# A change to a kernel

A Trainium2 kernel in raw Bass. Each change is traced through the code before it is run; then its result is given, and at the end why.

## The inputs

From the reference program:

~~~python
D_MODEL = 1024
BATCH = 1
SEQ = 256
DEPTH = 2
HEAD_DIM = 64
N_SB_HEADS = 12
SB_WIDTH = N_SB_HEADS * HEAD_DIM
N_MEM_HEADS = 4
MEM_WIDTH = N_MEM_HEADS * HEAD_DIM
MEM_TOKENS = 256
MIX_WIDTH = SB_WIDTH + MEM_WIDTH
POOL_WINDOWS = (2, 4, 8, 16)
N_POOL_GROUPS = len(POOL_WINDOWS)
POOL_WIDTH = SB_WIDTH
POOL_GROUP = POOL_WIDTH // N_POOL_GROUPS
D_FF = -(-8 * D_MODEL // (3 * 256)) * 256
SB_BLOCK = 128
N_A_LAYERS = DEPTH // 2
N_B_LAYERS = DEPTH - N_A_LAYERS
EPS = 1e-6
DEPTH_2 = 1
PLE_DIM = 256
RMS_EPS = 1e-6
A_HEAD_DIM = 64
A_HEADS = D_MODEL // 128
A_WIDTH = A_HEADS * A_HEAD_DIM
MOBA_BLOCK = 256
MOBA_TOPK = 3
Q_CHUNK = 16
REL_BUCKETS = 32
REL_MAX_EXACT = REL_BUCKETS // 2
REL_MAX_DIST = 128
B_HEAD_DIM = 64
B_HEADS = D_MODEL // 128
B_WIDTH = B_HEADS * B_HEAD_DIM
DECAY_RANK = 64
ICLR_RANK = 64
GN_EPS = 64e-5
A_COLS = 4 * A_WIDTH
RW_COLS = 4 * B_WIDTH + DECAY_RANK + ICLR_RANK
IN_COLS = A_COLS + RW_COLS + 2 * D_MODEL
_drawn_inputs = setup_inputs
def setup_inputs(seed=0):
    out = dict(first_inputs(seed))
    for name, value in second_inputs(seed + 1).items():
        if name != "x":
            out[name + "_2"] = value
    return out
def setup_inputs(seed=0):
    import zlib
    import numpy as np
    out = dict(_drawn_inputs(seed))
    spreads = {}
    factors = {'mem_norm': 8.0,
     'b_norm_mix': 6.059,
     'k_k_2': 13.474,
     'ln_x_b_2': 4.283,
     'kv_norm': 3.185,
     'b_norm_ffn': 4.811}
    for name, (base, spread) in spreads.items():
        noise = np.random.default_rng([zlib.crc32(name.encode()), seed]).standard_normal(out[name].shape)
        drawn = base * np.exp(spread * noise) if base else spread * noise
        out[name] = __import__('jax').numpy.asarray(drawn.astype(out[name].dtype))
    for name, factor in factors.items():
        out[name] = (out[name] * factor).astype(out[name].dtype)
    return out
~~~

## The kernel

This version passes the check below. Parts that the changes do not touch are left out, as marked.

~~~python
from contextlib import ExitStack
import numpy as np
import concourse.bass as bass
from concourse import mybir
from concourse.alu_op_type import AluOpType as ALU
ACT = mybir.ActivationFunctionType
F32 = mybir.dt.float32
F32R = mybir.dt.float32r
AX_X = mybir.AxisListType.X
P = 128
D = 1024
T = 256
KD = D // P
HALF = 64
NSB = 12
# ... lines 16 to 18 left out
EPS = 1e-6
# ... lines 20 to 32 left out
N_DN = 2 * KD
# ... lines 34 to 51 left out
U_OUT2 = U_PB + 2
U_EUP = U_OUT2 + 4
U_EGATE = U_EUP + 1
# ... lines 55 to 60 stand in the diff
    g = u
    for u0 in (U_DNA, U_DNB):
        g -= max(0, min(u - u0, N_DN)) - max(0, min(u - u0, N_DN)) // 2
    g += 3 * max(0, min(u - U_EUP, 1)) + max(0, min(u - U_PA, 4))
    return g
# ... lines 66 to 73 left out
N_VEC = _at
# ... lines 75 to 98 left out
def program(nc, io, out):
    ctx = ExitStack()
    with ctx:
        def sem(name):
            return ctx.enter_context(nc.semaphore(name))
# ... lines 104 to 113 left out
        vec = sb("vec", [P, N_VEC])
        gfp = sb("gfp", [P, KD])
        fnsq = sb("fnsq", [P, KD])
        RS = sb("RS", [P, 2, T])
        RSC = sb("RSC", [P, 2, 2])
        RV = sb("RV", [P, T + 2])
        ACC = sb("ACC", [P, 2, T])
        SQT = sb("SQT", [P, 2, T])
        ident = sb("ident", [P, P])
        ones = sb("ones", [P, P])
# ... lines 124 to 145 left out
        GU = sb("GU", [P, 2, 2, T], F32, block1)
# ... lines 147 to 154 left out
        SA = sb("SA", [P, 6, PADW], F32, layer_a)
        SB = sb("SB", [P, 6, PADW], F32, layer_a)
# ... lines 157 to 174 left out
        C = sb("C", [P, 17, T + 1], F32, block2)
        AI = sb("AI", [P, 4, T], F32, block2)
        KK = sb("KK", [P, 4, T], F32, block2)
        BON = sb("BON", [P, 4, T], F32, block2)
        SGT = sb("SGT", [P, 16, T], F32, block2)
# ... lines 180 to 227 left out
        front = ctx.enter_context(nc.psum_tensor("ps01", [P, 2, 512], F32))
        ps = [front[:, 0, :], front[:, 1, :]]
        ps += [ctx.enter_context(nc.psum_tensor(f"ps{i}", [P, 512], F32)) for i in range(2, 6)]
        both = ctx.enter_context(nc.psum_tensor("ps67", [P, 2, 512], F32))
        ps += [both[:, 0, :], both[:, 1, :]]
        PROJ, STAT, LOG, TRA, OUTP = ps[0:2], ps[2], ps[3:5], ps[5], ps[6:8]
# ... lines 234 to 238 left out
        unit_done = sem("unit_done")
        evac_done = sem("evac_done")
# ... lines 241 to 248 left out
        sq_done, stat_done, rv_done, rs_done = sem("sq_done"), sem("stat_done"), sem("rv_done"), sem("rs_done")
# ... lines 250 to 278 left out
        state_done, inverse_done, gn_sq, gn_rv, gn_rs = (sem("state_done"), sem("inverse_done"), sem("gn_sq"),
                                                         sem("gn_rv"), sem("gn_rs"))
# ... lines 281 to 286 stand in the diff
        table = nc.dram_tensor("bias_table", (8, 2 * T), F32).ap()
        block = ctx.enter_context(nc.Block())
        def need(eng, semaphore, count):
            if not isinstance(count, int) or count > 0:
                eng.wait_ge(semaphore, count)
# ... lines 292 to 301 left out
        def width(u):
            return DN_TILES * P if U_DNA <= u < U_DNA + N_DN or U_DNB <= u < U_DNB + N_DN else UNIT
# ... lines 304 to 325 left out
        for h in range(NSB):
            ahead = h % 2 == 1 and h + 1 < NSB
# ... lines 328 to 470 left out
        def _(pe):
# ... lines 472 to 474 left out
            def bank_free(g):
                if not isinstance(g, int) or g >= 2:
                    pe.wait_ge(evac_done, g - 1)
# ... lines 478 to 503 left out
            def tokens(u, s, g, gp, rh, rl, k0=0, between=None):
# ... lines 505 to 519 left out
                last.then_inc(unit_done, 1)
# ... lines 521 to 530 left out
            def stats_both():
                pe.wait_ge(sq_done, 32)
                pe.wait_ge(rv_done, 5)
# ... lines 534 to 537 left out
                last.then_inc(stat_done, 1)
            def stats(n, cols):
                if n == 6:
                    pe.wait_ge(plain_done, 1)
                    pe.wait_ge(rv_done, 6)
                    nc.tensor.matmul(STAT[:, 0:T], ones[:, :], ACC[:, 0, :], start=True, stop=True,
                                     skip_group_check=True).then_inc(stat_done, 1)
                    return
                need(pe, rv_done, n)
                if n < 2:
                    pe.wait_ge(sums_done, n + 1)
                    last = nc.tensor.matmul(STAT[:, 0:T], ones[:, :], ACC[:, n, :], start=True, stop=True,
                                            skip_group_check=True)
                    if n == 0:
                        for i in range(2):
                            last = nc.tensor.matmul(STAT[:, T + i:T + i + 1], ACC[:, 0, i * P:(i + 1) * P], ones[:, 0:1],
# ... lines 554 to 567 stand in the diff
                            last = nc.tensor.matmul(STAT[:, T + i:T + i + 1], ACC[:, b, i * P:(i + 1) * P], ones[:, 0:1],
                                                    start=False, stop=(b == 1), skip_group_check=True)
                last.then_inc(stat_done, 1)
            def simple(rh, rl, k0, ready, kind=channels):
                def unit(u):
                    g = first_group(u)
# ... lines 574 to 578 left out
            def unit_mv(u):
# ... lines 580 to 594 left out
            def half(u, n):
                g = first_group(u)
                if n == 0:
                    bank_free(g)
                dst = PROJ[g % 2][:, n * T:(n + 1) * T]
                if u in V_UNITS:
                    for k in range(KD):
                        if n == 0 and k % 4 == 0:
                            half_ready(u, k // 4)
                        xh, xl = (r[:, k, n * P:(n + 1) * P] for r in (XH, XL))
                        wh, wl = (w[:, u % 4, k * T:(k + 1) * T] for w in (hi, lo))
                        nc.tensor.matmul(dst, xh, wh, start=(n == 0 and k == 0), stop=False, skip_group_check=True)
                        nc.tensor.matmul(dst, xh, wl, start=False, stop=False, skip_group_check=True)
                        last = nc.tensor.matmul(dst, xl, wh, start=False, stop=(k == KD - 1), skip_group_check=True)
                else:
                    half_ready(u, n)
                    for k in range(KD):
                        c = slice((n * KD + k) * P, (n * KD + k + 1) * P)
                        last = product(dst, hi[:, u % 4, c], lo[:, u % 4, c], HH[:, 8 + k, :], HL[:, 8 + k, :],
                                       n == 0 and k == 0, k == KD - 1)
                if n == 1:
                    last.then_inc(unit_done, 1)
            def out_part(j, m, n0, n1):
# ... lines 618 to 630 left out
                if m == 1 and n1 == 8:
                    last.then_inc(unit_done, 1)
            def gu(u0):
                layer = 0 if u0 == U_GUA else 1
                g0 = first_group(u0)
                ready = from_x(8 + 16 * layer)
                def unit(u, s):
# ... lines 638 to 646 left out
                    last.then_inc(unit_done, 1)
                unit(u0, u0 % 4)
                stats(2 + 2 * layer, False)
                over_units(pe, u0 + 1, N_GU - 1, unit)
# ... lines 651 to 665 stand in the diff
                        if k == 0:
                            half_ready(u, 0)
                        if k == 6:
                            half_ready(u, 1)
                        c = slice(k * P, (k + 1) * P)
                        t = h * DN_TILES + k
                        last = wide_product(DOWN[turn], hi[:, s, c], lo[:, s, c], H2[:, :, t, :],
                                            h == 0 and k == 0, h == 1 and k == DN_TILES - 1)
# ... lines 674 to 683 stand in the diff
                layer, h = divmod(g, 4)
                q = HALF * (h % 2)
                return (QM[q:q + HALF, h // 2, :], MK[q:q + HALF, layer, h // 2, :],
                        lambda sj: MV[:, layer, sj, h * HALF:(h + 1) * HALF], q)
            def logits(g):
                if g % 2:
                    return
                pe.wait_ge(evac_done, first_group(U_IN) + 1)
# ... lines 692 to 694 left out
                for i in range(2):
                    for n in (g, g + 1):
                        Q, K, _, _ = operands(n)
# ... lines 698 to 700 left out
            def turn(g):
# ... lines 702 to 720 left out
            def grouped(b):
# ... lines 722 to 724 left out
                src = {0: SA, 1: SB, 2: SA, 3: SB}
# ... lines 726 to 748 left out
            def blogits(g):
# ... lines 750 to 755 left out
                for i in range(2):
                    for n in both:
                        Q, K, _, _ = operands(n)
# ... lines 759 to 778 left out
            def sbz(h):
# ... lines 780 to 786 left out
                for own in (True, False):
                    for n in (h, h + 1):
                        q = HALF * (n % 2)
                        Q, K = QT[q:q + HALF, n // 2, :], KT[q:q + HALF, n // 2, :]
                        if own:
                            nc.tensor.matmul(z_bank(n)[:, 0:P], K[:, P:T], Q[:, P:T], start=True, stop=False,
                                             skip_group_check=True)
                        else:
                            nc.tensor.matmul(z_bank(n)[:, P:3 * P], K[:, 0:P], Q, start=False, stop=False,
                                             skip_group_check=True)
                for n in (h, h + 1):
                    nc.tensor.matmul(z_bank(n)[:, 0:2 * P], unit[:, :], notbefore[:, :], start=False, stop=False,
                                     skip_group_check=True).then_inc(sb_z, 1)
# ... lines 800 to 822 left out
            def keep_busy(n):
                for _ in range(n):
                    nc.tensor.matmul(STAT[:, 0:P], ones[:, :], ones[:, :], start=True, stop=True, skip_group_check=True)
# ... lines 826 to 1084 left out
            def chunks(g):
# ... lines 1086 to 1098 left out
                for ctl in range(2):
                    for hh in range(2):
                        even, odd = rows_of(0), rows_of(1)
# ... lines 1102 to 1133 left out
            def state(g):
# ... lines 1135 to 1147 left out
            def yt(g):
# ... lines 1149 to 1165 left out
            def gn(g):
# ... lines 1167 to 1171 left out
            def gn2(g):
                pe.wait_ge(gn_sq, g + 1)
                token_sums(GN, YQ, 2)
            def gn3(g):
                pe.wait_ge(gn_rs, g + 1)
                to_channels((GN,))
            def pair_of(u0, groups, ready):
                for k0, k1 in groups:
                    for u in (u0, u0 + 1):
                        g = first_group(u)
                        for m in range(2):
# ... lines 1183 to 1186 left out
                            for k in range(k0, k1):
                                ready(k)
                                c = slice((m * KD + k) * P, (m * KD + k + 1) * P)
                                last = product(PROJ[g % 2][:, m * T:(m + 1) * T], hi[:, u % 4, c], lo[:, u % 4, c],
                                               XH[:, k, :], XL[:, k, :], m == 0 and k == 0, k == KD - 1)
                        if k1 == KD:
# ... lines 1193 to 1198 stand in the diff
                    pe.wait_ge(ph_ready, 2)
                half_ready(U_EUP, j // 2)
                rows(U_EUP, first_group(U_EUP) + j, 4 * j, 2, PH, PL).then_inc(part_done if j < 3 else unit_done, 1)
            def unit_pb(u):
                g = first_group(u)
# ... lines 1204 to 1211 left out
                last.then_inc(unit_done, 1)
            def unit_out2(u):
                if u > U_OUT2 + 1:
# ... lines 1215 to 1222 stand in the diff
                elif u == U_EGATE + 3:
                    g = first_group(u)
                    bank_free(g)
                    for m in range(2):
# ... lines 1227 to 1231 left out
                        last.then_inc(half_out if m == 0 else unit_done, 1)
            run({
# ... lines 1234 to 1243 left out
                "logits": logits, "turn": turn, "pv": pv, "grouped": grouped,
                "half": half, "out_part": out_part, "blogits": blogits, "bturn": bturn, "bpv": bpv, "sbz": sbz, "sbcum": sbcum, "sbpv": sbpv,
# ... lines 1246 to 1252 stand in the diff
            def split_hi(u, s, n):
                h = n // 2 if n == UNIT else 6 * P
                if isinstance(u, int) and u == 1:
                    act.wait_ge(one_in, 16)
                elif isinstance(u, int):
# ... lines 1258 to 1268 left out
            def loop_units(u0, n, body):
                if n >= 8:
                    with act.Fori(0, n // 4) as i:
                        for j in range(4):
                            ahead = u0 + j + AHEAD
# ... lines 1274 to 1282 left out
            def ahead(u):
                if U_OUTA <= u < N_UNITS - AHEAD:
                    split_hi(u + AHEAD, (u + AHEAD) % 4, width(u + AHEAD))
# ... lines 1286 to 1288 left out
            def rstd(n, cols):
                act.wait_ge(rv_done, n + 1)
                last = nc.scalar.activation(RS[:, n % 2, :], RV[:, 0:T], ACT.Sqrt)
                if cols:
                    last = nc.scalar.activation(RSC[:, n % 2, :], RV[:, T:T + 2], ACT.Sqrt)
                last.then_inc(rs_done, 1)
            act.dma_start(vec[:, :], io["vec"]).then_inc(vecs_in, 16)
            def mem_in_():
# ... lines 1297 to 1301 left out
                def tiles(k0, k1):
                    for k in range(k0, k1):
                        split_tile(HH[:, 8 + k, :], MEM[:, k, :], vec[:, VEC["mem_norm"] + k:VEC["mem_norm"] + k + 1], eh_ready)
# ... lines 1305 to 1318 left out
            def mem_sum():
                nc.scalar.activation(SQ8[:, 0:4, :], MEM[:, 0:4, :], ACT.Square).then_inc(squared, 1)
            def x_square():
                act.wait_ge(sums_done, 1)
                nc.scalar.activation(SQ8[:, :, :], X[:, :, :], ACT.Square).then_inc(squared, 1)
            def unit_mv(u):
# ... lines 1325 to 1349 left out
            def gu(u0):
                layer = 0 if u0 == U_GUA else 1
                m0 = N_GU * layer
                def lower_terms(u, s):
                    act.wait_ge(unit_done, u + 1)
# ... lines 1355 to 1360 left out
                def hidden(u, s):
# ... lines 1362 to 1367 left out
                    src = GU[:, g, 1, :] if isinstance(m, int) else GU[:, g, 1:2, :]
                    nc.scalar.activation(dst, src, ACT.Copy).then_inc(hh_ready, 1)
# ... lines 1370 to 1374 left out
                for u in range(u0 + N_GU - 5, u0 + N_GU):
                    step(u, u % 4, width(u + AHEAD))
            def down(u0):
                layer = 0 if u0 == U_DNA else 1
# ... lines 1379 to 1385 stand in the diff
                        else:
                            dst, src, gain = (a[:, bass.ds(m, 1)] if a is gains else a[:, bass.ds(m, 1), :]
                                              for a in (XH, X, gains))
# ... lines 1389 to 1402 stand in the diff
                for k in range(4 * part, 4 * part + 4):
                    split_tile(HH[:, 8 + k, :], X[:, k, :], vec[:, c + k:c + k + 1], eh_ready)
            def soft(g):
                act.wait_ge(att_max, g + 1)
                need(act, att_turned, g - 1)
# ... lines 1408 to 1417 left out
            def turn(g):
# ... lines 1419 to 1427 left out
            def grouped(b):
                act.wait_ge(grouped_done, b + 1)
                bank = (LOG[0], LOG[1], OUTP[0])[b]
                for t in (2 * b, 2 * b + 1):
                    c = VEC["a_scale"] + t
                    nc.scalar.activation(HH[:, t, :], bank[:, (t % 2) * T:(t % 2 + 1) * T], ACT.Copy,
                                         scale=vec[:, c:c + 1]).then_inc(mh_ready, 1)
# ... lines 1435 to 1440 left out
            def half(u, n):
                h = UNIT // 2
                v = u + AHEAD
                if n == 0:
                    act.wait_ge(loaded[v % 4], arrived(v))
                nc.scalar.activation(hi[:, v % 4, n * h:(n + 1) * h], raw[:, v % 4, n * h:(n + 1) * h],
                                     ACT.Copy).then_inc(hi_ready, 1)
# ... lines 1448 to 1491 left out
            def split_half(u, half):
                if u < N_UNITS:
                    h = UNIT // 2
                    if half == 0:
                        act.wait_ge(loaded[u % 4], 16 * (u // 4 + 1))
                    nc.scalar.activation(hi[:, u % 4, half * h:(half + 1) * h], raw[:, u % 4, half * h:(half + 1) * h],
                                         ACT.Copy).then_inc(hi_ready, 1)
# ... lines 1499 to 1598 left out
            def tok(g, kind):
# ... lines 1600 to 1604 left out
                else:
                    src = ps[b][:, :].rearrange("p (q h c) -> p h q c", q=4, h=2)
# ... lines 1607 to 1631 left out
            def yt(g):
# ... lines 1633 to 1637 left out
            def gn(g):
                skip(GN)
            def gn2(g):
                skip(GN)
                act.wait_ge(gn_rv, g + 1)
                nc.scalar.activation(NR[:, 0:8], NR[:, 0:8], ACT.Sqrt).then_inc(gn_rs, 1)
            def gn3(g):
# ... lines 1645 to 1649 left out
            def unit_pb(u):
# ... lines 1651 to 1660 left out
                    split_tile(PH[:, k, :], PIN[:, k, :], None, ph_ready)
            def out2_first():
                ahead(U_OUT2)
# ... lines 1664 to 1674 stand in the diff
                    act.wait_ge(part_done, 5 + j)
                else:
                    act.wait_ge(unit_done, U_EUP + 1)
# ... lines 1678 to 1685 stand in the diff
                    split_tile(XH[:, m, :], X[:, m, :], None, xh_ready)
                    if m == 0:
                        eup(3)
                    if m in (3, 5):
                        split_half(U_EGATE + 2, (m - 3) // 2)
                nc.scalar.preload_act_table_set("sigmoid_and_others")
            def unit_egate(u):
# ... lines 1693 to 1697 left out
                if j < 3:
                    act.wait_ge(unit_done, u + 1)
# ... lines 1700 to 1702 left out
                for m in range(2):
                    if m == 0:
                        act.wait_ge(half_out, 1)
                    else:
                        act.wait_ge(unit_done, u + 1)
                    nc.scalar.activation(SIG[:, j % 2, m, :], ps[(g % 2, ST)[m]][:, m * T:(m + 1) * T],
                                         ACT.Sigmoid).then_inc(sig_done, 1)
            run({
                "rw_first": rw_first, "unit_rw": ahead, "unit_lr": ahead, "low": low, "kk": kk, "kk_norm": kk_norm,
                "bonus": bonus, "exps": exps, "z_silu": z_silu, "fill": fill, "fill_split": fill_split, "gate_sig": gate_sig,
                "mlog": mlog, "madd": madd, "mturn": mturn, "mpv": mpv, "tok": tok, "grams": grams, "lv": lv,
                "level_y": level_y, "level_n": level_n, "apply": apply, "chunks": chunks, "sa": sa, "yt": yt,
                "gn": gn, "gn2": gn2, "gn3": gn3, "gn4": gn4, "unit_pb": unit_pb, "unit_out2": unit_out2, "eup": lambda j: eup(j) if j < 3 else None, "out2_first": out2_first, "shift": shift, "tanh": tanh, "keys_in": keys_in, "mix_in": mix_in,
# ... lines 1716 to 1722 stand in the diff
                "half": half, "out_part": out_part, "blogits": bsoft, "bturn": bturn, "bpv": bpv, "sblog": sblog, "sbexp": sbexp, "sbpv": sbpv, "log_table": log_table,
            })
        @block.vector
        def _(dve):
            chain = [0]
            def link(ins):
                chain[0] += 1
                ins.then_inc(dve_chain, 1)
                dve.wait_ge(dve_chain, chain[0])
# ... lines 1732 to 1737 left out
            def ahead(u):
                if U_OUTA <= u < N_UNITS - AHEAD:
                    split_lo(u + AHEAD, (u + AHEAD) % 4, width(u + AHEAD))
# ... lines 1741 to 1747 left out
            def rstd(n, cols, eps=EPS):
                w = T + 2 if cols else T
                dve.wait_ge(stat_done, n + 1)
                need(dve, rs_done, n)
                link(nc.vector.tensor_scalar(RV[:, 0:w], STAT[:, 0:w], 1.0 / D, eps, ALU.mult, ALU.add))
                nc.vector.reciprocal(RV[:, 0:w], RV[:, 0:w]).then_inc(rv_done, 1)
            def scaled(u, dst, n, factor=None, then=True):
                dve.wait_ge(unit_done, u + 1)
                dve.wait_ge(rs_done, n + 1)
                src = bank_of(u).rearrange("p (a b) -> p a b", a=2)
# ... lines 1758 to 1764 left out
            def mem_in_():
# ... lines 1766 to 1770 left out
                def tiles(k0, k1):
                    for k in range(k0, k1):
                        dve.wait_ge(eh_ready, k + 1)
                        c = VEC["mem_norm"] + k
                        lower(HL[:, 8 + k, :], MEM[:, k, :], vec[:, c:c + 1], HH[:, 8 + k, :]).then_inc(el_ready, 1)
# ... lines 1776 to 1831 left out
            def pool(j):
# ... lines 1833 to 1835 left out
                def add(dst, src, by, t0, t1):
# ... lines 1837 to 1863 left out
            def unit_out(u):
# ... lines 1865 to 1870 left out
                src = bank_of(u).rearrange("p (a b) -> p a b", a=2)
# ... lines 1872 to 1886 left out
            def gu(u0):
                layer = 0 if u0 == U_GUA else 1
                m0 = N_GU * layer
                g0 = first_group(u0)
                if layer == 0:
                    dve.wait_ge(table_stored, 16)
                def hidden_in(u, s):
                    dve.wait_ge(lower_in, u + (1 + m0 - u0))
                    banks = GATE_UP[(s - u0) % 2]
                    nc.vector.tensor_tensor(GU[:, s % 2, :, :], GU[:, s % 2, :, :], banks[:, :, 0:T],
                                            ALU.add).then_inc(evac_done, 1)
                    dve.wait_ge(evac_done, u + (g0 - u0 + 1))
# ... lines 1899 to 1917 left out
                dve.wait_ge(rs_done, 3 + 2 * layer)
# ... lines 1919 to 1923 left out
            def down(u0):
                layer = 0 if u0 == U_DNA else 1
                g0 = first_group(u0)
                c = VEC["kv_norm"]
                gains = vec[:, c:c + KD] if layer == 0 else gfp[:, :]
                def tile(a, m):
# ... lines 1930 to 1940 stand in the diff
                        dve.wait_ge(x_part, m + (8 * layer + 1))
                        nc.vector.tensor_tensor(tile(X, m), tile(X, m), lower_, ALU.add).then_inc(x_done, 1)
                        dve.wait_ge(x_done, count)
                        dve.sem_inc(evac_done, 1)
                    late = isinstance(m, int) and m == KD - 1
                    if n and not late:
                        split_lo(u + AHEAD, (s + AHEAD) % 4, n)
                    if odd:
                        dve.wait_ge(xh_ready, m + (16 + 16 * layer + 1))
                        nc.vector.scalar_tensor_tensor(tile(XL, m), tile(X, m), tile(gains, m), tile(XH, m).bitcast(F32),
# ... lines 1951 to 1962 stand in the diff
                    rstd(3, True)
                scaled(u, KT[:, 2 * j:2 * j + 2, :], 3)
# ... lines 1965 to 1970 left out
            def esplit(part):
                c = VEC["b_norm_mix"]
                for k in range(4 * part, 4 * part + 4):
                    dve.wait_ge(eh_ready, 8 + k + 1)
                    lower(HL[:, 8 + k, :], X[:, k, :], vec[:, c + k:c + k + 1], HH[:, 8 + k, :]).then_inc(el_ready, 1)
# ... lines 1976 to 1980 left out
            def soft(g):
                dve.wait_ge(att_exp, g + 1)
                if g < 4:
                    nc.vector.reciprocal(RC[:, g % 2, :], SM[:, g % 2, :]).then_inc(rc_done, 1)
# ... lines 1985 to 1989 left out
            def pv(g):
                if g % 2:
                    t = SBT + (g % 4) // 2
                    count = {1: 1, 3: 8, 5: 15, 7: 16}[g]
                    dve.wait_ge(mh_ready, count)
# ... lines 1995 to 1997 left out
            def half(u, n):
                if n == 1 and u == Q_UNITS[0]:
                    evict_q(u)
                split_half(u + AHEAD, n)
                if n == 1 and u in V_UNITS:
                    evict_v(u)
                elif n == 1 and u != Q_UNITS[0]:
                    evict_q(u)
# ... lines 2006 to 2071 left out
            def take(u, dst, factor=None):
                dve.wait_ge(unit_done, u + 1)
                if factor is None:
                    ins = nc.vector.tensor_tensor(dst, halves(bank_of(u)), twice(RS[:, 1, :]), ALU.mult)
                else:
                    ins = nc.vector.scalar_tensor_tensor(dst, halves(bank_of(u)), factor, twice(RS[:, 1, :]), ALU.mult, ALU.mult)
# ... lines 2078 to 2083 left out
            def split_half(u, half):
                if u < N_UNITS:
                    h = UNIT // 2
                    part = slice(half * h, (half + 1) * h)
                    dve.wait_ge(hi_ready, u * 2 + 1 + half)
                    nc.vector.tensor_tensor(lo[:, u % 4, part], raw[:, u % 4, part], hi[:, u % 4, part].bitcast(F32),
                                            ALU.subtract).then_inc(lo_ready, 1)
# ... lines 2091 to 2306 left out
            def yt(g):
                skip(NB, NA)
            def gn(g):
# ... lines 2310 to 2314 left out
            def gn2(g):
# ... lines 2316 to 2319 left out
            def gn3(g):
# ... lines 2321 to 2336 left out
            def unit_pb(u):
                g = first_group(u)
                for half in range(2):
# ... lines 2340 to 2342 left out
                    else:
                        dve.wait_ge(unit_done, u + 1)
                    dve.wait_ge(gates_done, 8)
                    a, b = SGT[:, 2 * j:2 * j + 2, :], SGT[:, 8 + 2 * j:10 + 2 * j, :]
                    nc.vector.tensor_tensor(b, halves(PROJ[(g + half) % 2][:, :]), b, ALU.mult).then_inc(evac_done, 1)
                    dve.wait_ge(evac_done, g + half + 1)
                    nc.vector.tensor_tensor(a, a, b, ALU.add).then_inc(merged, 1)
                    split_half(u + AHEAD, half)
                    dve.wait_ge(merged, j + 1)
                    for m in (2 * j, 2 * j + 1):
                        dve.wait_ge(xh_ready, 40 + m + 1)
                        lower(XL[:, m, :], SGT[:, m, :], None, XH[:, m, :]).then_inc(xl_ready, 1)
            def out2_first():
                ahead(U_OUT2)
                ahead(U_OUT2 + 1)
            def unit_out2(u):
                j = u - U_OUT2
                dve.wait_ge(unit_done, u + 1)
# ... lines 2361 to 2384 stand in the diff
            def unit_egate(u):
                j = u - U_EGATE
                dve.wait_ge(evac_done, first_group(u))
                for m0, m1 in ((0, 2),) if j < 3 else ((0, 1), (1, 2)):
                    s = SIG[:, j % 2, m0:m1, :]
                    dve.wait_ge(sig_done, 2 * j + m1)
                    if m1 == 2:
                        dve.sem_inc(evac_done, 1)
                    link(nc.vector.tensor_tensor(s, s, E[:, 2 * j + m0:2 * j + m1, :], ALU.mult))
                    x = X[:, 2 * j + m0:2 * j + m1, :]
                    nc.vector.tensor_tensor(x, x, s, ALU.add).then_inc(out_ready, m1 - m0)
                if j == 0:
                    ahead(U_EGATE + 1)
            run({
# ... lines 2399 to 2412 stand in the diff
                "logits": logits, "soft": soft, "pv": pv, "half": half, "out_part": out_part, "blogits": blogits, "bnorm": bnorm, "bpv": bpv, "sblog": sblog, "sbpv": sbpv,
            })
        @block.gpsimd
        def _(pool):
            chain = [0]
            def link(ins):
                chain[0] += 1
                ins.then_inc(pool_chain, 1)
                pool.wait_ge(pool_chain, chain[0])
# ... lines 2422 to 2435 left out
            def mem_sum():
# ... lines 2437 to 2475 left out
            def residual(n, base):
                def tiles(*_):
                    for m in range(KD):
                        pool.wait_ge(x_done, base + m + 1)
                        squares(n, m, X[:, m, :])
# ... lines 2481 to 2493 left out
            def bias(h):
# ... lines 2495 to 2498 left out
                for i in range(2):
                    src = bass.AP(table.tensor, h * 2 * T + i * P, [[1, P], [1, T]])
# ... lines 2501 to 2508 left out
            def out2(u):
                if u == U_OUT2 + 3:
                    pool.wait_ge(stat_done, 7)
                    base = 32
                    for m in range(6):
                        pool.wait_ge(y_sq, m // 2 + 1)
                        a, q = ACC[:, m % 2, :], SGT[:, m, :]
                        if m < 2:
                            nc.gpsimd.tensor_copy(a, q).then_inc(sq_done, 1)
                        else:
                            pool.wait_ge(sq_done, base + m)
                            nc.gpsimd.tensor_tensor(a, a, q, ALU.add).then_inc(sq_done, 1)
# ... lines 2521 to 2529 left out
def tiles(w):
    k, m = w.shape
    return w.reshape(k // P, P, m // P, P).transpose(0, 2, 1, 3)
# ... lines 2533 to 2535 left out
def token_units(w):
    t = tiles(w)
    k, m = t.shape[:2]
    return t.reshape(k, m // 2, 2, P, P).transpose(1, 3, 0, 2, 4).reshape(-1, P, UNIT)
def ffn_units(w):
# ... lines 2541 to 2548 stand in the diff
    return np.ascontiguousarray(x.reshape(T, -1, P).transpose(2, 1, 0))
def layout(i):
# ... lines 2551 to 2596 left out
~~~

## The check

Each version is built for the chip and then run in the instruction-level simulator with its race detector on. The run must end, and the outputs must be finite and agree with the reference within bounds. A version can fail by a data race, a semaphore race, a deadlock, NaN or inf, wrong values, a read of memory that it has not written, or a refusal by the build. The simulator fills memory that was never written with NaN and refuses most reads of bytes that still belong to an earlier tile.

## Change 1, to the kernel above

~~~diff
--- before.py
+++ after.py
@@ -55,6 +55,8 @@
 N_UNITS = U_EGATE + 4
 UNIT = 16 * P
 DN_TILES = KF // 2
+DN_FIRST = [(0, 0), (1, 0), (0, 1), (1, 1)]
+DN_REST = [(m, h) for m in range(2, KD) for h in range(2)]
 SLOTS = 4
 AHEAD = 2
 def first_group(u):
@@ -281,6 +283,7 @@
         part_done, rest_done, mixed_in, key_mix = sem("part_done"), sem("rest_done"), sem("mixed_in"), sem("key_mix")
         y_sq, sum_taken, half_out = sem("y_sq"), sem("sum_taken"), sem("half_out")
         kk_done, rn_done, scan_done, s_ready = sem("kk_done"), sem("rn_done"), sem("scan_done"), sem("s_ready")
+        root_in = sem("root_in")
         yb_done, ybh_ready, ybl_ready, merged = sem("yb_done"), sem("ybh_ready"), sem("ybl_ready"), sem("merged")
         y_done, p_in, ph_ready, pl_ready, sig_done, out_ready = (sem("y_done"), sem("p_in"), sem("ph_ready"),
                                                                  sem("pl_ready"), sem("sig_done"), sem("out_ready"))
@@ -554,14 +557,19 @@
                                                     start=False, stop=True, skip_group_check=True)
                     last.then_inc(stat_done, 1)
                     return
-                pe.wait_ge(sq_done, 8 * (n - 1) if n < 6 else 8 * (n - 2) - 2)
+                if n == 7:
+                    pe.wait_ge(sq_done, 8 * (n - 2) - 2)
+                    for q, tile in enumerate((ACC[:, 0, :], ACC[:, 1, :], SGT[:, 6, :], SGT[:, 7, :])):
+                        if q == 2:
+                            pe.wait_ge(y_sq, 4)
+                        for i in range(2):
+                            last = nc.tensor.matmul(STAT[:, T + i:T + i + 1], tile[:, i * P:(i + 1) * P], ones[:, 0:1],
+                                                    start=(q == 0 and i == 0), stop=(q == 3), skip_group_check=True)
+                    last.then_inc(stat_done, 1)
+                    return
+                pe.wait_ge(sq_done, 8 * (n - 1))
                 nc.tensor.matmul(STAT[:, 0:T], ones[:, :], ACC[:, 0, :], start=True, stop=False, skip_group_check=True)
                 last = nc.tensor.matmul(STAT[:, 0:T], ones[:, :], ACC[:, 1, :], start=False, stop=True, skip_group_check=True)
-                if n == 7:
-                    pe.wait_ge(y_sq, 4)
-                    for m in (6, 7):
-                        last = nc.tensor.matmul(STAT[:, 0:T], ones[:, :], SGT[:, m, :], start=False, stop=(m == 7),
-                                                skip_group_check=True)
                 if cols:
                     for i in range(2):
                         for b in range(2):
@@ -651,15 +659,12 @@
             def down(u0):
                 layer = 0 if u0 == U_DNA else 1
                 g0 = first_group(u0)
-                def half(u, s):
-                    h = (s - u0) % 2
-                    turn = ((s - u0) % 4) // 2
+                def half(u, s, turn, h):
                     if h == 0:
-                        g = (u - u0) // 2 + g0 if isinstance(u, int) else None
-                        if g is not None:
-                            bank_free(g)
+                        if half_i[0] is None:
+                            bank_free(g0 + turn)
                         else:
-                            pe.wait_ge(evac_done, half_i[0] * 2 + (g0 + turn - 1))
+                            pe.wait_ge(evac_done, half_i[0] * 2 + (g0 + turn + 1))
                     if h == 1:
                         pe.wait_ge(hl_ready, N_GU * (layer + 1))
                     for k in range(DN_TILES):
@@ -674,10 +679,12 @@
                     last.then_inc(unit_done, 1)
                 pe.wait_ge(hl_ready, N_GU * layer + DN_TILES)
                 half_i = [None]
-                with pe.Fori(0, N_DN // 4) as i:
+                for j, (m, h) in enumerate(DN_FIRST):
+                    half(u0 + j, (u0 + j) % 4, m, h)
+                with pe.Fori(0, N_DN // 4 - 1) as i:
                     half_i[0] = i
                     for j in range(4):
-                        half(i * 4 + (u0 + j), (u0 + j) % 4)
+                        half(i * 4 + (u0 + 4 + j), (u0 + j) % 4, j // 2, j % 2)
             def first_k(u):
                 return from_x(16) if u == U_K else None
             def operands(g):
@@ -1193,6 +1200,11 @@
                             last.then_inc(unit_done, 1)
             def out2_first():
                 pair_of(U_OUT2, ((0, 6), (6, 8)), from_x(40))
+            def root():
+                pe.wait_ge(rs_done, 8)
+                for i in range(2):
+                    last = nc.tensor.transpose(STAT[:, i * P:(i + 1) * P], RSC[:, 1, i:i + 1].to_broadcast([P, P]), ident[:, :])
+                last.then_inc(root_in, 1)
             def eup(j):
                 if j == 0:
                     pe.wait_ge(pl_ready, 2)
@@ -1215,8 +1227,6 @@
                     simple(XH, XL, 0, lambda u: None)(u)
             def unit_egate(u):
                 if u == U_EGATE:
-                    pe.wait_ge(rv_done, 8)
-                    keep_busy(8)
                     pair_of(u, tuple((k, k + 1) for k in range(KD)), from_x(48))
                 elif u == U_EGATE + 2:
                     simple(XH, XL, 0, lambda u: None)(u)
@@ -1246,7 +1256,7 @@
                 "rw_first": rw_first, "unit_rw": unit_rw, "unit_lr": unit_lr, "low": low, "kk": kk, "kk_norm": kk_norm,
                 "bonus": bonus, "fill": fill, "mlog": mlog, "mturn": mturn, "mpv": mpv, "tok": tok, "grams": grams, "lv": lv,
                 "level_y": level_y, "level_n": level_n, "apply": apply, "chunks": chunks, "scan": scan, "sa": sa,
-                "state": state, "yt": yt, "gn": gn, "gn2": gn2, "gn3": gn3, "unit_pb": unit_pb, "unit_out2": unit_out2, "out2_first": out2_first, "eup": eup, "unit_egate": unit_egate,
+                "state": state, "yt": yt, "gn": gn, "gn2": gn2, "gn3": gn3, "unit_pb": unit_pb, "unit_out2": unit_out2, "out2_first": out2_first, "eup": eup, "root": root, "unit_egate": unit_egate,
             })
         @block.scalar
         def _(act):
@@ -1379,7 +1389,7 @@
                 def half(u, s, n, m):
                     if n:
                         split_hi(u + AHEAD, (s + AHEAD) % 4, n)
-                    if (s - u0) % 2 == 1:
+                    if m is not None:
                         act.wait_ge(x_done, m + (8 + 16 * layer + 1))
                         if isinstance(m, int):
                             dst, src, gain = XH[:, m, :], X[:, m, :], gains[:, m:m + 1]
@@ -1389,14 +1399,16 @@
                         nc.scalar.activation(dst, src, ACT.Copy, scale=gain).then_inc(xh_ready, 1)
                 c = VEC["kv_norm"]
                 gains = vec[:, c:c + KD] if layer == 0 else gfp[:, :]
-                with act.Fori(0, N_DN // 4 - 1) as i:
+                for j, (m, h) in enumerate(DN_FIRST):
+                    half(u0 + j, (u0 + j) % 4, DN_TILES * P, m if h else None)
+                with act.Fori(0, N_DN // 4 - 2) as i:
                     for j in range(4):
-                        ahead_u = u0 + j + AHEAD
+                        ahead_u = u0 + 4 + j + AHEAD
                         arrivals_at["now"] = (i, {ahead_u % 4: ahead_u})
-                        half(i * 4 + (u0 + j), (u0 + j) % 4, DN_TILES * P, i * 2 + j // 2)
+                        half(i * 4 + (u0 + 4 + j), (u0 + j) % 4, DN_TILES * P, i * 2 + (2 + j // 2) if j % 2 else None)
                 for j in range(N_DN - 4, N_DN):
                     u = u0 + j
-                    half(u, u % 4, width(u + AHEAD) if u + AHEAD < N_UNITS else 0, j // 2)
+                    half(u, u % 4, width(u + AHEAD) if u + AHEAD < N_UNITS else 0, j // 2 if j % 2 else None)
             def esplit(part):
                 c = VEC["b_norm_mix"]
                 act.wait_ge(unit_done, U_K)
@@ -1664,11 +1676,20 @@
                 ahead(U_OUT2 + 1)
             def unit_out2(u):
                 j = u - U_OUT2
-                act.wait_ge(evac_done, first_group(u) + 1)
+                if j == 2:
+                    ahead(u + 1)
                 act.wait_ge(xl_ready, 48)
-                nc.scalar.activation(SGT[:, 2 * j:2 * j + 2, :], SGT[:, 8 + 2 * j:10 + 2 * j, :], ACT.Square).then_inc(y_sq, 1)
-                if 0 < j < 3:
+                if j < 3:
+                    act.wait_ge(evac_done, first_group(u) + 1)
+                    src = SGT[:, 8 + 2 * j:10 + 2 * j, :]
+                else:
+                    act.wait_ge(unit_done, u + 1)
+                    src = PROJ[first_group(u) % 2][:, :].rearrange("p (a b) -> p a b", a=2)
+                nc.scalar.activation(SGT[:, 2 * j:2 * j + 2, :], src, ACT.Square).then_inc(y_sq, 1)
+                if j == 1:
                     ahead(u + 1)
+                if j == 3:
+                    split_half(U_EGATE + 1, 0)
             def eup(j):
                 g = first_group(U_EUP)
                 if j < 3:
@@ -1678,8 +1699,11 @@
                 act.wait_ge(evac_done, g + j)
                 nc.scalar.activation(E[:, 2 * j:2 * j + 2, :], PROJ[(g + j) % 2][:, :].rearrange("p (a b) -> p a b", a=2),
                                      ACT.Copy).then_inc(evac_done, 1)
-                if j < 2:
-                    split_half(U_EGATE + 1, j)
+                if j == 0:
+                    split_half(U_EGATE + 1, 1)
+            def root_column():
+                act.wait_ge(rv_done, 8)
+                nc.scalar.activation(RSC[:, 1, :], RV[:, T:T + 2], ACT.Sqrt).then_inc(rs_done, 1)
             def post():
                 for m in range(KD):
                     act.wait_ge(y_done, m + 1)
@@ -1716,7 +1740,7 @@
                 "p_in": p_in_, "post": post, "unit_egate": unit_egate,
                 "hi": lambda u: split_hi(u, u % 4, UNIT), "split": lambda u: split_hi(u, u % 4, UNIT),
                 "mem_in": mem_in_, "x_in": x_in_, "unit_mk": lambda u: rstd(0, True) if u == 0 else None,
-                "mem_sum": mem_sum, "x_square": x_square, "unit_mv": unit_mv, "stats": lambda n, c: rstd(n, c) if n != 7 else None, "root": lambda: rstd(7, False),
+                "mem_sum": mem_sum, "x_square": x_square, "unit_mv": unit_mv, "stats": lambda n, c: rstd(n, c) if n != 7 else root_column(),
                 "unit_qm": unit_qm, "unit_out": unit_out, "gu": gu, "down": down,
                 "unit_k": ahead, "esplit": esplit,
                 "soft": soft, "norm": norm, "turn": turn, "pv": pv, "grouped": grouped,
@@ -1930,11 +1954,10 @@
                     if isinstance(m, int):
                         return a[:, m:m + 1] if a is gains else a[:, m:m + 1, :]
                     return a[:, bass.ds(m, 1)] if a is gains else a[:, bass.ds(m, 1), :]
-                def half(u, s, n, m):
-                    odd = (s - u0) % 2 == 1
-                    turn = ((s - u0) % 4) // 2
-                    count = m + (8 + 16 * layer + 1)
+                def half(u, s, n, m, turn):
+                    odd = m is not None
                     if odd:
+                        count = m + (8 + 16 * layer + 1)
                         dve.wait_ge(unit_done, u + 1)
                         upper, lower_ = (DOWN[turn][:, n * T:(n + 1) * T].rearrange("p (a b) -> p a b", a=1) for n in range(2))
                         nc.vector.tensor_tensor(tile(X, m), tile(X, m), upper, ALU.add).then_inc(x_part, 1)
@@ -1951,12 +1974,14 @@
                                                        ALU.mult, ALU.subtract).then_inc(xl_ready, 1)
                     if n and late:
                         split_lo(u + AHEAD, (s + AHEAD) % 4, n)
-                with dve.Fori(0, N_DN // 4 - 1) as i:
+                for j, (m, h) in enumerate(DN_FIRST):
+                    half(u0 + j, (u0 + j) % 4, DN_TILES * P, m if h else None, m)
+                with dve.Fori(0, N_DN // 4 - 2) as i:
                     for j in range(4):
-                        half(i * 4 + (u0 + j), (u0 + j) % 4, DN_TILES * P, i * 2 + j // 2)
+                        half(i * 4 + (u0 + 4 + j), (u0 + j) % 4, DN_TILES * P, i * 2 + (2 + j // 2) if j % 2 else None, j // 2)
                 for j in range(N_DN - 4, N_DN):
                     u = u0 + j
-                    half(u, u % 4, width(u + AHEAD) if u + AHEAD < N_UNITS else 0, j // 2)
+                    half(u, u % 4, width(u + AHEAD) if u + AHEAD < N_UNITS else 0, j // 2 if j % 2 else None, (j % 4) // 2)
             def unit_k(u):
                 j = K_UNITS.index(u)
                 if j == 0:
@@ -2361,24 +2386,30 @@
                 nc.vector.tensor_copy(SGT[:, 8 + 2 * j:10 + 2 * j, :], halves(bank_of(u))).then_inc(evac_done, 1)
                 if 0 < j < 3:
                     ahead(u + 1)
+                if j == 3:
+                    split_half(U_EGATE + 1, 0)
+            def root_column():
+                dve.wait_ge(stat_done, 8)
+                need(dve, rs_done, 7)
+                link(nc.vector.tensor_scalar(RV[:, T:T + 2], STAT[:, T:T + 2], 1.0 / D, EPS, ALU.mult, ALU.add))
+                nc.vector.reciprocal(RV[:, T:T + 2], RV[:, T:T + 2]).then_inc(rv_done, 1)
+                split_half(U_EGATE + 1, 1)
             def p_in_():
                 for k in range(2):
                     dve.wait_ge(ph_ready, k + 1)
                     lower(PL[:, k, :], PIN[:, k, :], None, PH[:, k, :]).then_inc(pl_ready, 1)
             def post():
-                dve.wait_ge(rs_done, 8)
+                dve.wait_ge(root_in, 1)
                 dve.wait_ge(h_ready, 8)
                 def lower_of(m):
                     dve.wait_ge(xh_ready, 48 + m + 1)
                     lower(XL[:, m, :], X[:, m, :], None, XH[:, m, :]).then_inc(xl_ready, 1)
                 for m in range(KD):
                     c = VEC["g_post_2"] + m
-                    link(nc.vector.scalar_tensor_tensor(SGT[:, 8 + m, :], SGT[:, 8 + m, :], vec[:, c:c + 1], RS[:, 1, :],
+                    link(nc.vector.scalar_tensor_tensor(SGT[:, 8 + m, :], SGT[:, 8 + m, :], vec[:, c:c + 1], STAT[:, 0:T],
                                                         ALU.mult, ALU.mult))
                     nc.vector.tensor_tensor(X[:, m, :], X[:, m, :], SGT[:, 8 + m, :], ALU.add).then_inc(y_done, 1)
-                    if m == 0:
-                        split_half(U_EGATE + 1, 1)
-                    else:
+                    if m > 0:
                         lower_of(m - 1)
                 lower_of(KD - 1)
                 ahead(U_EGATE)
@@ -2399,14 +2430,13 @@
                 "rw_first": rw_first, "unit_rw": unit_rw, "unit_lr": unit_lr, "shift": shift, "low": low, "kk": kk,
                 "kk_norm": kk_norm, "keys": keys, "bonus": bonus, "bonus_out": bonus_out, "decays": decays, "hats": hats, "late": ahead, "fill": fill, "fill_split": fill_split,
                 "out2_first": out2_first,
-                "eup": lambda j: split_half(U_EGATE + 1, 0) if j == 1 else None,
                 "mlog": mlog, "madd": madd, "mnorm": mnorm, "mturn": mturn, "mpv": mpv,
                 "tok": tok, "grams": grams, "lv": lv, "level_y": level_y, "level_n": level_n, "apply": apply,
                 "chunks": chunks, "scan": scan, "sa": sa, "yt": yt, "gn": gn, "gn2": gn2, "gn3": gn3, "gn4": gn4,
                 "unit_pb": unit_pb, "unit_out2": unit_out2, "p_in": p_in_, "post": post, "unit_egate": unit_egate,
                 "consts": consts, "table": table_, "lo": split_half, "split": lambda u: split_lo(u, u % 4, UNIT) if u != 2 else None,
                 "mem_in": mem_in_, "x_in": x_in_, "unit_mk": unit_mk,
-                "stats": lambda n, c: rstd(n, c) if n in (6, 7) else None,
+                "stats": lambda n, c: {6: lambda: rstd(6, c), 7: root_column}.get(n, lambda: None)(),
                 "unit_qm": unit_qm, "unit_pool": unit_pool, "pool": pool, "mem_sum": lambda: sum_of(0), "x_sum": lambda: sum_of(1), "grouped": grouped,
                 "unit_out": unit_out, "gu": gu, "down": down,
                 "unit_k": unit_k, "esplit": esplit,
@@ -2541,8 +2571,9 @@
     t = tiles(w).transpose(1, 0, 2, 3)
     return np.stack([t[:KF], t[KF:]], 1).reshape(KF, 16, P, P).transpose(0, 2, 1, 3).reshape(-1, P, UNIT)
 def down_units(w):
-    t = tiles(w).transpose(1, 0, 2, 3)
-    return t.reshape(N_DN, DN_TILES, P, P).transpose(0, 2, 1, 3).reshape(-1, P, DN_TILES * P)
+    t = tiles(w).transpose(1, 0, 2, 3).reshape(KD, 2, DN_TILES, P, P)
+    t = np.stack([t[m, h] for m, h in DN_FIRST + DN_REST])
+    return t.transpose(0, 2, 1, 3).reshape(-1, P, DN_TILES * P)
 def columns(v):
     return v.reshape(-1, P).T
 def on_channels(x):
~~~

### Trace

1. The hunks in order.
- `DN_FIRST`, `DN_REST`: new order of the down units, (0,0),(1,0),(0,1),(1,1), then m = 2..7 as before.
- New semaphore `root_in`.
- PE `stats`, n = 7: column sums of `ACC[:,0]`, `ACC[:,1]`, `SGT[:,6]`, `SGT[:,7]` into `STAT[:, T:T+2]`; waits on `sq_done`, `y_sq`.
- PE `down`: four units peeled, loop of 3 trips; `DOWN[turn]`, `evac_done`.
- PE `root`: waits `rs_done` 8, transposes `RSC[:,1,i]` into `STAT[:, 0:T]`, increments `root_in`.
- PE `unit_egate`: `rv_done` 8 wait and `keep_busy(8)` removed; `root` enters the PE table.
- ACT `down`: peeled, `m` passed in.
- ACT `unit_out2`: at j = 3 squares straight from `PROJ` after `unit_done`; `ahead` and `split_half` moved.
- ACT `eup`, `root_column` (Sqrt of `RV[:, T:T+2]` into `RSC[:,1,:]`); ACT table drops `root`.
- DVE `down`: peeled, `turn` passed in.
- DVE `unit_out2`, `root_column`, `post` (reads `STAT[:, 0:T]` after `root_in`); DVE table drops `eup`.
- Host `down_units`: weights in the new order.

2. PE `down`, with `N_DN = 16`. Peeled units: j=0 turn 0 h 0, `bank_free(g0)`; j=1 turn 1 h 0, `bank_free(g0+1)`; j=2, j=3 are h 1. Loop trip i covers m = 2+2i+turn and waits `evac_done >= 2i+g0+turn+1`, which is `g - 1` for g = g0+m. Trip 0: g0+1, g0+2. Trip 2: g0+5, g0+6. Do DVE's counts reach these? DVE adds one `evac_done` per odd half: m=0 at u0+2 gives g0+1, m=1 at u0+3 gives g0+2. So m=2 reuses `DOWN[0]` after m=0 is drained. The waits match.

3. ACT and DVE `down`. Peeled: m is None, None, 0, 1, with turn = m. Loop `N_DN // 4 - 2 = 2` trips: m = 2,3 then 4,5 at j = 1,3, turn `j // 2`. Tail j = 12..15: m = 6 at 13, 7 at 15, turn 0 and 1. Total 4+8+4 = 16 units. DVE waits `unit_done >= u+1`: m=0 completes at unit u0+2 on PE, m=1 at u0+3. The expression `A if j % 2 else None` binds the whole sum. Host order `DN_FIRST + DN_REST` equals PE's order. Could the two open groups clear each other's bits? `DOWN[turn]` is read as `[:, n*T:(n+1)*T]` for n = 0,1, 512 fp32, a whole bank per turn. The definition of `DOWN` is left out. The printed widths give each group its own bank.

4. Does the peel deadlock? PE j=1 needs `evac_done >= g0`, all groups of `gu` drained, and `hi`/`lo` of u0+1. Both come from DVE code that precedes `down` and depends only on earlier PE units. No cycle is formed by the printed waits.

5. PE `stats(7)`. `sq_done >= 38` equals Pool's base 32 plus six tiles. Only q=0, i=0 has `start=True`; q=0, i=1 finds its bit clear and overwrites, and later q add. The Trainium skill, PSUM — Partial Sum Buffer, names this idiom valid for disjoint columns, here T and T+1. `SGT[:,6:8]` is read after `y_sq >= 4`. The `need(pe, rv_done, 7)` above the hunk still guards DVE's earlier read of `STAT`. The sums are right.

6. The root chain. DVE `root_column` waits `stat_done` 8, reads `STAT[:, T:T+2]`, raises `rv_done` to 8. ACT waits `rv_done` 8, writes `RSC[:,1,:]`, raises `rs_done` to 8. PE `root` waits `rs_done` 8, so its write to the `STAT` bank follows DVE's read. DVE `post` waits `root_in` 1, attached to the last transpose; matmuls complete in order. The transpose of a column broadcast along the free dim gives out[r, c] = `RSC[c,1,i]`, token c of half i on every row, the layout `RS[:,1,:]` had. The operand is fp32 from SBUF into PSUM, and `scalar_tensor_tensor` takes one PSUM tensor. `keep_busy(8)` wrote `STAT[:, 0:P]` and is gone together with the `rv_done` wait that guarded it. The place of `root` in the schedule is left out; the old ACT table held the name and the old `post` waited for the `rs_done` 8 that it raised, so the step exists.

7. Moved splits. `split_half(U_EGATE+1, 0)` at j=3 and half 1 later keep the same count and order of `hi_ready` and `lo_ready` increments on each engine. Slot (U_EGATE+1) % 4 was last used by unit U_EGATE-3 = U_OUT2+2, since U_EGATE = U_OUT2+5. ACT and DVE both wait `unit_done >= U_OUT2+4` first at j=3, so that slot is free. ACT's `ahead(u+1)` at j=2 now runs first: it fills the slot of U_EGATE, last used by U_OUT2+1. ACT at j=1 waited `evac_done >= first_group+1`, which follows `unit_done` of that unit. That move is ordered.

8. ACT `unit_out2` at j=3, u = U_OUT2+3, g = `first_group(u)`. The lines are:
`act.wait_ge(unit_done, u + 1)`
`src = PROJ[first_group(u) % 2][:, :]...`
`nc.scalar.activation(SGT[:, 6:8, :], src, ACT.Square)`.
DVE's `unit_out2` for the same u:
`dve.wait_ge(unit_done, u + 1)`
`nc.vector.tensor_copy(SGT[:, 14:16, :], halves(bank_of(u))).then_inc(evac_done, 1)`.
`bank_of` is left out; the unit is built by `simple` with `g = first_group(u)`, and ACT's source must be the bank DVE drains for the squares to be meant. Both read all 128 partitions of one bank, released by the same `unit_done` value. Does anything order them? ACT's wait on `evac_done >= g+1` now stands under `if j < 3`. `xl_ready >= 48` is met in `unit_pb`, long before. DVE shows no wait on `y_sq` before its copy. So a ScalarE read and a VectorE read of one bank overlap. The Trainium skill, PSUM — Partial Sum Buffer, states that two engines on the same bank and quadrant collide, read against read included, and that colliding readers mostly get wrong data. This is a PSUM bank conflict.

9. The next writer of that bank. Group g+2 is `first_group(U_EUP) + 1`, PE's `eup(1)`, on the same `PROJ[g % 2]`. The body of `rows` is left out. By the `bank_free` rule it needs `evac_done >= g+1`, which DVE's copy alone supplies. The other printed wait, `half_ready(U_EUP, 0)`, concerns ACT's split issued at j=1, before the Square. If `stats(7)` stands before `eup(1)` on PE, its `y_sq >= 4` wait orders the write; that order is left out. This second race is possible, not shown.

10. Weighing. The down reorder, the column statistics and the root chain close on printed lines, so deadlock and wrong values are not expected from them. The broadcast operand of the transpose is a small risk of refusal at build; no printed line shows it illegal, and the Trainium skill does not say. The unordered ACT and DVE reads of `PROJ[g % 2]` at j=3 lack an ordering edge on every schedule and rank first. The possible PE overwrite of step 9 is of the same class. The forecast is a data race by PSUM bank conflict in `unit_out2`.

Verdict before the run: it fails with a data race (chance of passing: 30 in 100).

### Result

The version failed with a data race.

~~~text
PsumBankConflict: PSUM bank conflict (core 0): Activation READ(ps01) and the earlier DVE READ(ps01) both use PSUM bank 0, partitions 0-31, and nothing orders them: the earlier instruction is DVE instruction #957 and engine Activation is only synchronized with DVE instructions through #954.
Prior Instruction I-10056 : DVE TensorCopy wait:S[unit_done]>=135 out=[dt.float32@SGT_set+3584:[[4096, 128], [1, 512]]] in=[dt.float32@ps01_set:[[1024, 128], [1, 512]]]  update:S[evac_done]++1
Current Instruction I-7908 : ACT Activation wait:S[unit_done]>=135 out=[dt.float32@SGT_set+1536:[[4096, 128], [1, 512]]] in=[dt.float32@ps01_set:[[1024, 128], [1, 512]], 0, 1, 0] func=ActivationFunctionType.Square  update:S[y_sq]++1
~~~

## Trying a fix

Step 8 found it: `DVE TensorCopy` and ACT's `Square` share `unit_done>=135`, bank 0 of `ps01`. DVE must wait for `y_sq` 4 before copying; then `evac_done` covers both reads, closing step 9's overwrite too. Moving ACT after the copy would leave that overwrite to the `y_sq >= 4` wait of `stats(7)`, whose place before `eup(1)` is left out.

~~~diff
--- before.py
+++ after.py
@@ -2384,4 +2384,6 @@
                 j = u - U_OUT2
                 dve.wait_ge(unit_done, u + 1)
+                if j == 3:
+                    dve.wait_ge(y_sq, 4)
                 nc.vector.tensor_copy(SGT[:, 8 + 2 * j:10 + 2 * j, :], halves(bank_of(u))).then_inc(evac_done, 1)
                 if 0 < j < 3:
~~~

ACT's fourth `Square` raises `y_sq` to 4 on completion, so the copy follows that read, and PE's reuse of the bank follows the copy. ACT reaches the `Square` with only DVE's copy of j = 2 and earlier work behind it, so no cycle forms. The count of `evac_done` is unchanged. The remaining risk is a second fault in the root chain or the moved splits, whose schedule is left out. Chance of passing: 80 in 100.

The patched version passed the check.

The run confirms that DVE's wait on `y_sq` orders the two reads without a deadlock; the patched version was not run on a chip. The patch cures the fault: the early Square stays, and DVE's copy, and the bank release behind it, come later. "closing step 9's overwrite too" rests on the left-out `rows`, by the `bank_free` rule, and no run tested it alone.

## Why change 1 failed

The rule comes from the Trainium skill, PSUM — Partial Sum Buffer: two engines must not access one bank × quadrant at once, and two reads count. Before the change ACT's Square read only the SBUF copy, after the wait on `evac_done`, so it never touched PSUM. A chip could go wrong too: by that page overlapping ScalarE and VectorE reads raise `PSUM_COLLISION` and mostly return wrong data.

The trace in hindsight. The forecast was right, and step 8 decided it with the pair the message names. Step 4 is false in one detail: it says that `evac_done` and `hi`/`lo` of u0+1 come from DVE code, but `hi` is written by ACT (`nc.scalar.activation(hi[...])`) and only `lo` by DVE. Its conclusion of no deadlock stands, since the patched version has the same `down` and ran to the end.

Step 8 inferred the left-out `bank_of`; both instructions read `ps01`, which confirms it. Step 3 rested on the left-out `DOWN`, step 6 on the unseen place of `root`, step 9 on `rows` and the schedule.

Step 9's second race, PE's `eup(1)` overwriting the bank under ACT's read, is absent from the patched version if `rows` waits by the `bank_free` rule. Whether it stood in the failing version is not shown. The broadcast transpose operand of step 10 was accepted by the build.

To carry over. When a change moves an engine's read from an SBUF copy to the PSUM bank itself, list the other engines that read or write that bank in the same quadrants and check that a semaphore orders them. Two reads released by the same producer increment can still collide on a bank × quadrant when nothing orders one after the other.
